# Router front end shared between Scalar and Vector engines, fewer Vector self-waits in routing, later expert weight prefetch, early Ln table touch

A Trainium2 kernel in raw Bass, reviewed for correctness before it was run.

## The reference

~~~python
import math
import jax, jax.numpy as jnp
from jax import lax
import numpy as np
D_MODEL = 1024
BATCH = 1
SEQ = 512
DEPTH = 2
GRID_W = 64
Q_BLOCK = 128
HEAD_DIM = 64
EPS = 1e-6
A_HEADS = 8
A_KV_HEADS = 2
A_GROUP = A_HEADS // A_KV_HEADS
A_WIDTH = A_HEADS * HEAD_DIM
A_KV_WIDTH = A_KV_HEADS * HEAD_DIM
ROPE_THETA = 10000.0
B_WIDTH = D_MODEL // 2
B_GROUPS = 8
CONV_WIDTH = 31
EVEN_IN = A_WIDTH + 2 * A_KV_WIDTH + 2 * B_WIDTH
EVEN_MIX = A_WIDTH + B_WIDTH
C_HEADS = 8
C_HEAD_DIM = D_MODEL // (2 * C_HEADS)
C_WIDTH = 2 * C_HEADS * C_HEAD_DIM
ODD_IN = 3 * C_WIDTH
REL_BUCKETS = 32
REL_MAX_DIST = 128
MOE_GROUPS = 4
MOE_PER_GROUP = 8
MOE_EXPERTS = MOE_GROUPS * MOE_PER_GROUP
MOE_TOPK = 2
MOE_HIDDEN = 512
MOE_BLOCK = 128
N_EVEN = (DEPTH + 1) // 2
N_ODD = DEPTH // 2
kernel_name = 'hybrid_gqa_conformer_diffattn_hmoe_encoder'
def _rmsnorm(x, g, eps=EPS):
    xf = x.astype(jnp.float32)
    y = xf * lax.rsqrt(jnp.mean(xf * xf, axis=-1, keepdims=True) + eps)
    return (y * g.astype(jnp.float32)).astype(x.dtype)
def _rope_1d(x, pos):
    m = x.shape[-1] // 2
    inv = ROPE_THETA ** (-jnp.arange(m, dtype=jnp.float32) / m)
    ang = pos.astype(jnp.float32)[:, None] * inv[None, :]
    cos = jnp.cos(ang)[:, None, :]
    sin = jnp.sin(ang)[:, None, :]
    xf = x.astype(jnp.float32)
    x1, x2 = xf[..., :m], xf[..., m:]
    return jnp.concatenate([x1 * cos - x2 * sin, x2 * cos + x1 * sin], axis=-1).astype(x.dtype)
def _grid_positions(seq_len):
    rows = seq_len // GRID_W
    r, c = jnp.meshgrid(jnp.arange(rows, dtype=jnp.int32), jnp.arange(GRID_W, dtype=jnp.int32), indexing='ij')
    return r.reshape(-1), c.reshape(-1)
def _axial_rope(x, row, col):
    half = x.shape[-1] // 2
    return jnp.concatenate([_rope_1d(x[..., :half], row), _rope_1d(x[..., half:], col)], axis=-1)
def _t5_bucket(rel):
    nb = REL_BUCKETS // 2
    max_exact = nb // 2
    ret = jnp.where(rel > 0, nb, 0).astype(jnp.int32)
    n = jnp.abs(rel)
    nf = jnp.maximum(n, 1).astype(jnp.float32)
    large = max_exact + (jnp.log(nf / max_exact) / math.log(REL_MAX_DIST / max_exact) * (nb - max_exact)).astype(jnp.int32)
    large = jnp.minimum(large, nb - 1)
    return ret + jnp.where(n < max_exact, n, large)
def _gqa_axial(q, k, v, q_norm, k_norm):
    B, S = q.shape[0], q.shape[1]
    row, col = _grid_positions(S)
    q = _axial_rope(_rmsnorm(q, q_norm), row, col)
    k = _axial_rope(_rmsnorm(k, k_norm), row, col)
    nb = S // Q_BLOCK
    qb = q.reshape(B, nb, Q_BLOCK, A_KV_HEADS, A_GROUP, HEAD_DIM).transpose(1, 0, 3, 4, 2, 5)
    kt = k.transpose(0, 2, 1, 3)
    vt = v.transpose(0, 2, 1, 3)
    scale = HEAD_DIM ** -0.5
    def block(qblk):
        s = jnp.einsum('bkgqd,bksd->bkgqs', qblk, kt, preferred_element_type=jnp.float32) * scale
        p = jax.nn.softmax(s, axis=-1)
        return jnp.einsum('bkgqs,bksd->bkgqd', p.astype(vt.dtype), vt)
    o = lax.map(block, qb)
    return o.transpose(1, 0, 4, 2, 3, 5).reshape(B, S, A_WIDTH)
def _conformer_conv(u, conv_w, conv_b, gn_g, gn_b):
    B, S = u.shape[0], u.shape[1]
    a, gate = jnp.split(u, 2, axis=-1)
    h = a * jax.nn.sigmoid(gate)
    h = lax.conv_general_dilated(h, conv_w[:, None, :].astype(h.dtype), window_strides=(1,),
                                 padding=[(CONV_WIDTH // 2, CONV_WIDTH // 2)],
                                 dimension_numbers=('NWC', 'WIO', 'NWC'),
                                 feature_group_count=B_WIDTH) + conv_b.astype(h.dtype)
    hf = h.reshape(B, S, B_GROUPS, B_WIDTH // B_GROUPS).astype(jnp.float32)
    mu = jnp.mean(hf, axis=-1, keepdims=True)
    var = jnp.mean(jnp.square(hf - mu), axis=-1, keepdims=True)
    hn = ((hf - mu) * lax.rsqrt(var + 1e-5)).reshape(B, S, B_WIDTH)
    hn = hn * gn_g.astype(jnp.float32) + gn_b.astype(jnp.float32)
    return jax.nn.silu(hn).astype(u.dtype)
def _even_mixer(h, w_in, q_norm, k_norm, conv_w, conv_b, gn_g, gn_b, w_out):
    B, S, _ = h.shape
    z = h @ w_in
    q, k, v, u = jnp.split(z, [A_WIDTH, A_WIDTH + A_KV_WIDTH, A_WIDTH + 2 * A_KV_WIDTH], axis=-1)
    ya = _gqa_axial(q.reshape(B, S, A_HEADS, HEAD_DIM), k.reshape(B, S, A_KV_HEADS, HEAD_DIM),
                    v.reshape(B, S, A_KV_HEADS, HEAD_DIM), q_norm, k_norm)
    yb = _conformer_conv(u, conv_w, conv_b, gn_g, gn_b)
    return jnp.concatenate([ya, yb], axis=-1) @ w_out
def _diff_attention(h, w_in, lq1, lk1, lq2, lk2, subln, w_out, rel_bias, layer_idx):
    B, S, _ = h.shape
    z = h @ w_in
    q, k, v = jnp.split(z, 3, axis=-1)
    q = q.reshape(B, S, C_HEADS, 2, C_HEAD_DIM)
    k = k.reshape(B, S, C_HEADS, 2, C_HEAD_DIM)
    v = v.reshape(B, S, C_HEADS, 2 * C_HEAD_DIM)
    lam_init = 0.8 - 0.6 * math.exp(-0.3 * layer_idx)
    lam = (jnp.exp(jnp.sum(lq1.astype(jnp.float32) * lk1.astype(jnp.float32)))
           - jnp.exp(jnp.sum(lq2.astype(jnp.float32) * lk2.astype(jnp.float32))) + lam_init)
    nb = S // Q_BLOCK
    qb = q.reshape(B, nb, Q_BLOCK, C_HEADS, 2, C_HEAD_DIM).transpose(1, 0, 3, 4, 2, 5)
    kt = k.transpose(0, 2, 3, 1, 4)
    vt = v.transpose(0, 2, 1, 3)
    kpos = jnp.arange(S, dtype=jnp.int32)
    scale = C_HEAD_DIM ** -0.5
    def block(args):
        qblk, i = args
        qpos = i * Q_BLOCK + jnp.arange(Q_BLOCK, dtype=jnp.int32)
        bias = rel_bias[_t5_bucket(kpos[None, :] - qpos[:, None])]
        bias = bias.astype(jnp.float32).transpose(2, 0, 1)
        s = jnp.einsum('bhcqd,bhcsd->bhcqs', qblk, kt, preferred_element_type=jnp.float32) * scale
        p = jax.nn.softmax(s + bias[None, :, None], axis=-1)
        a = p[:, :, 0] - lam * p[:, :, 1]
        return jnp.einsum('bhqs,bhsd->bhqd', a.astype(vt.dtype), vt)
    o = lax.map(block, (qb, jnp.arange(nb, dtype=jnp.int32)))
    o = o.transpose(1, 0, 3, 2, 4).reshape(B, S, C_HEADS, 2 * C_HEAD_DIM)
    o = _rmsnorm(o, subln, 1e-5) * (1.0 - lam_init)
    return o.reshape(B, S, C_WIDTH) @ w_out
def _hier_moe(h, w_group, b_group, w_expert, b_expert, w1, w3, w2):
    B, S, D = h.shape
    N = B * S
    xt = h.reshape(N, D)
    pg = jax.nn.softmax((xt @ w_group).astype(jnp.float32) + b_group.astype(jnp.float32), axis=-1)
    g_val, g_idx = lax.top_k(pg, 1)
    g_val, g_idx = g_val[:, 0], g_idx[:, 0]
    el = ((xt @ w_expert).astype(jnp.float32) + b_expert.astype(jnp.float32)).reshape(N, MOE_GROUPS, MOE_PER_GROUP)
    el_g = el[jnp.arange(N), g_idx]
    pe = jax.nn.softmax(el_g, axis=-1)
    e_val, e_idx = lax.top_k(pe, MOE_TOPK)
    gate = g_val[:, None] * e_val / jnp.sum(e_val, axis=-1, keepdims=True)
    expert_id = g_idx[:, None] * MOE_PER_GROUP + e_idx
    A = N * MOE_TOPK
    flat_e = expert_id.reshape(-1).astype(jnp.int32)
    flat_w = gate.reshape(-1)
    flat_tok = jnp.arange(A, dtype=jnp.int32) // MOE_TOPK
    order = jnp.argsort(flat_e)
    se = flat_e[order]
    counts = jnp.bincount(flat_e, length=MOE_EXPERTS).astype(jnp.int32)
    pcounts = (counts + MOE_BLOCK - 1) // MOE_BLOCK * MOE_BLOCK
    starts = jnp.cumsum(counts) - counts
    pends = jnp.cumsum(pcounts)
    pstarts = pends - pcounts
    dest = pstarts[se] + (jnp.arange(A, dtype=jnp.int32) - starts[se])
    P = A + MOE_EXPERTS * MOE_BLOCK
    n_blk = P // MOE_BLOCK
    buf_tok = jnp.full((P,), N, dtype=jnp.int32).at[dest].set(flat_tok[order])
    buf_w = jnp.zeros((P,), dtype=h.dtype).at[dest].set(flat_w[order].astype(h.dtype))
    blk_e = jnp.minimum(jnp.searchsorted(pends, jnp.arange(n_blk, dtype=jnp.int32) * MOE_BLOCK, side='right'),
                        MOE_EXPERTS - 1).astype(jnp.int32)
    xb = xt.at[buf_tok].get(mode='fill', fill_value=0).reshape(n_blk, MOE_BLOCK, D)
    def expert_block(args):
        xblk, e = args
        return (jax.nn.silu(xblk @ w1[e]) * (xblk @ w3[e])) @ w2[e]
    yb = lax.map(expert_block, (xb, blk_e)).reshape(P, D)
    y = jnp.zeros((N, D), dtype=h.dtype).at[buf_tok].add(yb * buf_w[:, None], mode='drop')
    return y.reshape(B, S, D)
def setup_inputs(seed: int = 0) -> dict:
    key = jax.random.key(seed)
    ks = jax.random.split(key, 32)
    f32 = jnp.float32
    def nrm(k, shape, scale):
        return jax.random.normal(k, shape, f32) * scale
    def gain(k, shape):
        return 1.0 + 0.02 * jax.random.normal(k, shape, f32)
    D = D_MODEL
    return {
        'x': jax.random.normal(ks[0], (BATCH, SEQ, D), f32),
        'norm_mix': gain(ks[1], (DEPTH, D)),
        'norm_ffn': gain(ks[2], (DEPTH, D)),
        'norm_final': gain(ks[3], (D,)),
        'ev_w_in': nrm(ks[4], (N_EVEN, D, EVEN_IN), D ** -0.5),
        'ev_q_norm': gain(ks[5], (N_EVEN, HEAD_DIM)),
        'ev_k_norm': gain(ks[6], (N_EVEN, HEAD_DIM)),
        'ev_conv_w': nrm(ks[7], (N_EVEN, CONV_WIDTH, B_WIDTH), CONV_WIDTH ** -0.5),
        'ev_conv_b': nrm(ks[8], (N_EVEN, B_WIDTH), 0.02),
        'ev_gn_g': gain(ks[9], (N_EVEN, B_WIDTH)),
        'ev_gn_b': nrm(ks[10], (N_EVEN, B_WIDTH), 0.02),
        'ev_w_out': nrm(ks[11], (N_EVEN, EVEN_MIX, D), EVEN_MIX ** -0.5),
        'od_w_in': nrm(ks[12], (N_ODD, D, ODD_IN), D ** -0.5),
        'od_lam_q1': nrm(ks[13], (N_ODD, C_HEAD_DIM), 0.1),
        'od_lam_k1': nrm(ks[14], (N_ODD, C_HEAD_DIM), 0.1),
        'od_lam_q2': nrm(ks[15], (N_ODD, C_HEAD_DIM), 0.1),
        'od_lam_k2': nrm(ks[16], (N_ODD, C_HEAD_DIM), 0.1),
        'od_subln': gain(ks[17], (N_ODD, 2 * C_HEAD_DIM)),
        'od_w_out': nrm(ks[18], (N_ODD, C_WIDTH, D), C_WIDTH ** -0.5),
        'rel_bias': nrm(ks[19], (REL_BUCKETS, C_HEADS), 0.5),
        'moe_w_group': nrm(ks[20], (DEPTH, D, MOE_GROUPS), D ** -0.5),
        'moe_b_group': nrm(ks[21], (DEPTH, MOE_GROUPS), 0.01),
        'moe_w_expert': nrm(ks[22], (DEPTH, D, MOE_EXPERTS), D ** -0.5),
        'moe_b_expert': nrm(ks[23], (DEPTH, MOE_EXPERTS), 0.01),
        'moe_w1': nrm(ks[24], (DEPTH, MOE_EXPERTS, D, MOE_HIDDEN), D ** -0.5),
        'moe_w3': nrm(ks[25], (DEPTH, MOE_EXPERTS, D, MOE_HIDDEN), D ** -0.5),
        'moe_w2': nrm(ks[26], (DEPTH, MOE_EXPERTS, MOE_HIDDEN, D), MOE_HIDDEN ** -0.5),
    }
def reference(x, norm_mix, norm_ffn, norm_final, ev_w_in, ev_q_norm, ev_k_norm, ev_conv_w, ev_conv_b,
              ev_gn_g, ev_gn_b, ev_w_out, od_w_in, od_lam_q1, od_lam_k1, od_lam_q2, od_lam_k2, od_subln,
              od_w_out, rel_bias, moe_w_group, moe_b_group, moe_w_expert, moe_b_expert, moe_w1, moe_w3, moe_w2):
    for l in range(DEPTH):
        h = _rmsnorm(x, norm_mix[l])
        if l % 2 == 0:
            j = l // 2
            x = x + _even_mixer(h, ev_w_in[j], ev_q_norm[j], ev_k_norm[j], ev_conv_w[j], ev_conv_b[j],
                                ev_gn_g[j], ev_gn_b[j], ev_w_out[j])
        else:
            j = l // 2
            x = x + _diff_attention(h, od_w_in[j], od_lam_q1[j], od_lam_k1[j], od_lam_q2[j], od_lam_k2[j],
                                    od_subln[j], od_w_out[j], rel_bias, l)
        h = _rmsnorm(x, norm_ffn[l])
        x = x + _hier_moe(h, moe_w_group[l], moe_b_group[l], moe_w_expert[l], moe_b_expert[l],
                          moe_w1[l], moe_w3[l], moe_w2[l])
    return _rmsnorm(x, norm_final)
_drawn_inputs = setup_inputs
def setup_inputs(seed=0):
    import zlib
    import numpy as np
    out = dict(_drawn_inputs(seed))
    spreads = {}
    factors = {'norm_final': 9.07,
     'ev_q_norm': 5.047,
     'ev_k_norm': 4.614,
     'moe_b_group': 15.189,
     'od_subln': 3.725,
     'moe_b_expert': 2.721}
    for name, (base, spread) in spreads.items():
        noise = np.random.default_rng([zlib.crc32(name.encode()), seed]).standard_normal(out[name].shape)
        drawn = base * np.exp(spread * noise) if base else spread * noise
        out[name] = __import__('jax').numpy.asarray(drawn.astype(out[name].dtype))
    for name, factor in factors.items():
        out[name] = (out[name] * factor).astype(out[name].dtype)
    return out
~~~

## The kernel before

This version passed the check below.

Parts that the change does not touch are left out, as marked.

~~~python
import math
P = 128
T, D = 512, 1024
TT, KD = T // P, D // P
DEPTH = 2
HD = 64
A_HEADS, A_KV = 8, 2
A_HEADS_PER_KV = A_HEADS // A_KV
CONV_W = 31
C_HEADS = 8
NG, NPG, NE = 4, 8, 32
FH = 512
FK = FH // P
HH = FH // 2
SLOT = 64
NBLK = NE + 2 * T // SLOT
RING = 3
LAM_INIT = 0.8 - 0.6 * math.exp(-0.3 * 1)
NB_L0, NB_L1 = 6, 8
REL = 1024
RB_W = T + 3 * P
C_COLS = {}
# ... lines 23 to 28 left out
C_W = _at
P_COLS = {}
# ... lines 31 to 36 left out
P_W = _at
def build(nc, x, consts, params, bucket, norm_final, ev_w_in, ev_w_out, od_w_in, od_w_out, w1, w3, w2, out):
# ... lines 39 to 43 left out
    ALU, ACT, AX = mybir.AluOpType, mybir.ActivationFunctionType, mybir.AxisListType.X
    ctx = ExitStack()
    with ctx:
# ... lines 47 to 60 left out
        KB = 1024
        ctx.enter_context(nc.sbuf_tensor("arena", [P, (nc.sbuf_usable_end - base) // 4 - 64], F32))
# ... lines 63 to 65 left out
        rows_at = small_at + 8 * KB
        ring_at = rows_at + 16 * KB
        tail_at = ring_at + 144 * KB
        tail_size = nc.sbuf_usable_end - tail_at
        X = keep.take("X", [P, TT, D])
        CT = keep.take("CT", [P, C_W])
        PR = keep.take("PR", [P, P_W])
        stats = keep.take("stats", [P, 16])
        lamt = keep.take("lamt", [P, 8])
        def cst(name):
            a, w = C_COLS[name]
            return CT[:, a:a + w]
        def par(name):
            a, w = P_COLS[name]
            return PR[:, a:a + w]
        rows = Region(rows_at, 16 * KB)
        HN = rows.take("HN", [P, TT, D])
        PT = Region(rows_at, 16 * KB).take("PT", [P, 2, TT, T])
        ropetmp = Region(rows_at, 16 * KB).take("ropetmp", [P, TT, 640])
# ... lines 85 to 99 left out
        YG = Region(ring_at + 96 * KB, 32 * KB).take("YG", [P, 2 * TT, D])
# ... lines 101 to 157 left out
        OH = sm.take("OH", [P, TT, 2, NE])
# ... lines 159 to 174 left out
        B = [ctx.enter_context(nc.psum_tensor(f"bank{i}", [P, 512], F32)) for i in range(8)]
        hn_dram = [nc.dram_tensor(f"hn_dram{l}", (T, D), F32, kind="Internal").ap() for l in range(DEPTH)]
        y_dram = [nc.dram_tensor(f"y_dram{l}", (NBLK * SLOT, D), F32, kind="Internal").ap() for l in range(DEPTH)]
        skew_dram = nc.dram_tensor("skew_dram", (8, P, REL), F32, kind="Internal").ap()
        def sem(name):
            return ctx.enter_context(nc.semaphore(name))
# ... lines 181 to 198 left out
        s_rs = [sem("s_rs0"), sem("s_rs1")]
        s_pn = [sem("s_pn0"), sem("s_pn1")]
        s_tr = [sem("s_tr0"), sem("s_tr1")]
        s_pt = [sem("s_pt0"), sem("s_pt1")]
        s_o = [sem("s_o0"), sem("s_o1")]
        s_cathi = [sem("s_cathi0"), sem("s_cathi1")]
        s_cat = [sem("s_cat0"), sem("s_cat1")]
        s_ps2, s_kz, s_kzz, s_wb = sem("s_ps2"), sem("s_kz"), sem("s_kzz"), [sem("s_wb0"), sem("s_wb1")]
        s_osb, s_osq, s_ms, s_ors, s_on = (sem(n) for n in ("s_osb", "s_osq", "s_ms", "s_ors", "s_on"))
        s_oln, s_orms = sem("s_oln"), sem("s_orms")
        s_mix = [sem("s_mix0"), sem("s_mix1")]
        def sems2(name):
            return [sem(f"{name}_{l}") for l in range(DEPTH)]
        s_hnst, s_lgps, s_lgT, s_lgtr, s_rt, s_M, s_gexp, s_rank, s_cnt, s_nb, s_bst, s_sel, s_idx, s_tabs = (
            sem(n) for n in ("s_hnst", "s_lgps", "s_lgT", "s_lgtr", "s_rt", "s_M", "s_gexp", "s_rank", "s_cnt", "s_nb", "s_bst",
                             "s_sel", "s_idx", "s_tabs"))
        s_w13 = [[sem(f"s_w13_{l}_{s}") for s in range(RING)] for l in range(DEPTH)]
        s_w2 = [[sem(f"s_w2_{l}_{s}") for s in range(RING)] for l in range(DEPTH)]
        s_icol, s_xg, s_xtr, s_xT, s_g1, s_sg, s_h, s_htr, s_hT, s_g2, s_yev, s_yst = (
# ... lines 218 to 229 left out
        FEATURE_MAJOR = {1, 2, 3, 6, 7, 8, 9}
# ... lines 231 to 242 left out
        def split_hi(act, G, k):
# ... lines 244 to 251 left out
            elif G >= 1:
                act.wait_ge(s_gdone, 4 * G)
            act.activation(whi[:, u % 4, 0:w], raw[:, c % 2, k % 4, 0:w], ACT.Copy).then_inc(s_uhi, 1)
        def split_lo(dve, G, k):
            raw, whi, wlo = stage(G)
# ... lines 257 to 259 left out
            dve.tensor_tensor(wlo[:, u % 4, 0:w], raw[:, c % 2, k % 4, 0:w],
                              whi[:, u % 4, 0:w].bitcast(F32), ALU.subtract).then_inc(s_ulo, 1)
        def dense(pe, G, hi, lo, after=None, chunk=None):
            _, whi, wlo = stage(G)
            w = groups[G][2]
# ... lines 265 to 293 left out
        DVE_CHUNKS = 2
# ... lines 295 to 301 left out
        def _(sp):
# ... lines 303 to 307 left out
            sp.wait_ge(s_line, 2)
            sp.dma_start(skew_dram, line[:, :].unsqueeze(1).broadcast_to([8, P, REL])).then_inc(s_line_st, 16)
            load_group(sp, 1)
            def load_w13(l, s, e):
# ... lines 312 to 319 left out
            for l in range(DEPTH):
# ... lines 321 to 325 left out
                else:
# ... lines 327 to 335 left out
                    for h in range(2, C_HEADS):
                        sp.wait_ge(s_mx[1], 8 * (h - 1))
                        load_bias(sp, h)
                    load_group(sp, NB_L0 + NB_L1 - 1)
                sp.wait_ge(s_gdone, 4 * (NB_L0 if l == 0 else NB_L0 + NB_L1))
                if l == 1:
                    load_w13(1, 0, 0)
                load_w2(l, 0, 0)
                load_w13(l, 1, 1)
                load_w2(l, 1, 1)
                load_w13(l, 2, 2)
                sp.wait_ge(s_lgps, l + 1)
                load_w2(l, 2, 2)
                sp.wait_ge(s_bst, 2 * l + 2)
                def refill(s, e):
                    done = sp.snap(sp.value_load(blkI[0:1, slice(e - 2, e - 1) if isinstance(e, int) else bass.ds(e - 2, 1)],
                                                 min_val=1, max_val=NBLK))
                    sp.wait_ge(s_g1[l], done * 2)
                    load_w13(l, s, e)
                    sp.wait_ge(s_g2[l], done)
                    load_w2(l, s, e)
                with sp.Fori(1, NE // RING) as i:
# ... lines 358 to 362 left out
            sp.wait_ge(s_g2[1], tot)
            sp.dma_start(gfin[:, :], norm_final.rearrange("(a d) -> a d", a=1).broadcast_to([P, D])).then_inc(s_gfin, 16)
            sp.wait_ge(s_out, 16 * TT)
        @block.tensor
        def _(pe):
            ident = cst("ident")
            pe.wait_ge(s_const, 32)
            pe.wait_ge(s_bkt, 16)
            for j in range(2):
                pe.matmul(B[j][0:8, :], par("relb")[0:32, :], bkt[:, j * 512:j * 512 + 512], start=True, stop=True
                          ).then_inc(s_line_mm, 1)
            pe.wait_ge(s_line, 2)
            def transposes(i):
                for k in range(KD):
                    for t in range(TT):
                        if k == 0:
                            pe.wait_ge(s_hn, TT * i + t + 1)
                        last = pe.transpose(B[k][:, t * P:t * P + P], HN[:, t, k * P:k * P + P], ident)
                    last.then_inc(s_htps, 1)
            def mixer0():
                transposes(0)
                pe.wait_ge(s_lo, KD)
                def kv_transposes():
                    for j in range(2):
                        pe.wait_ge(s_kvT, j + 1)
                        for t in range(TT):
                            last = pe.transpose(B[6 + j][:, t * P:t * P + P], kvT[:, j, t * P:t * P + P], ident)
                        last.then_inc(s_kvtr, 1)
                for G in range(4):
# ... lines 392 to 400 left out
                N = A_HEADS * TT
# ... lines 402 to 427 left out
                def group_mean(c):
# ... lines 429 to 432 left out
                    if c >= 1:
                        pe.wait_ge(s_gcen, c)
                    pe.matmul(B[6][:, :], cst("blk64"), sg0[:, c, :], start=True, stop=True).then_inc(s_gmean, 1)
                def group_variance(c):
                    pe.wait_ge(s_gsq, c + 1)
                    if c >= 1:
                        pe.wait_ge(s_grs, c)
                    pe.matmul(B[7][:, :], cst("blk64"), P0[:, c % 2, :], start=True, stop=True).then_inc(s_gvar, 1)
                    if c < 3:
                        group_mean(c + 1)
                group_mean(0)
                dense(pe, 4, hi0, lo0, {c: (lambda c=c: group_variance(c)) for c in range(4)}, s_cat[0])
                dense(pe, 5, hi0, lo0)
            def mixer1():
                transposes(2)
                pe.wait_ge(s_lo, 3 * KD)
                for G in range(NB_L0, NB_L0 + 6):
                    dense(pe, G, hi1, lo1)
                pe.wait_ge(s_gfree[0], 4 * 5)
                pe.wait_ge(s_gfree[1], 4 * 5)
                def mean_squares(h):
                    pe.wait_ge(s_osq, h + 1)
                    if h >= 1:
                        pe.wait_ge(s_ors, h)
                    pe.matmul(B[7][:, :], cst("mean128"), osq[:, :], start=True, stop=True).then_inc(s_ms, 1)
                N = C_HEADS * TT
                for n in range(N + 4):
# ... lines 460 to 481 left out
                        for kt in range(TT):
                            last = pe.matmul(B[6][:, :], v1[:, kt, h * P:h * P + P], PT[:, h % 2, kt, :],
                                             start=kt == 0, stop=kt == TT - 1)
                        last.then_inc(s_o[1], 1)
                    if n >= 9 and n % TT == 1:
                        mean_squares((n - 9) // TT)
                dense(pe, 12, hi1, lo1, {1: lambda: mean_squares(C_HEADS - 1)}, s_cat[1])
                dense(pe, 13, hi1, lo1)
            def router(l):
                transposes(2 * l + 1)
                pe.wait_ge(s_lo, (2 * l + 2) * KD)
                w = par("wr").rearrange("p (l k n) -> p l k n", l=DEPTH, k=KD)
                for k in range(KD):
                    last = pe.matmul(B[0][0:NG + NE, :], w[:, l, k, :], hTf[:, k, :], start=k == 0, stop=k == KD - 1)
                last.then_inc(s_lgps, 1)
                pe.wait_ge(s_lgT, l + 1)
                for t in range(TT):
                    last = pe.transpose(B[1][:, t * 64:t * 64 + NG + NE], logT[:, t * P:t * P + P], ident[0:NG + NE, 0:NG + NE])
                last.then_inc(s_lgtr, 1)
                pe.wait_ge(s_M, l + 1)
                pe.wait_ge(s_cbf, 3)
                for t in range(TT):
                    for u in range(t + 1):
                        last = pe.matmul(B[2][:, t * NE:t * NE + NE], cbf[:, 0 if u == t else 1, :], Mb[:, u, :],
# ... lines 506 to 516 left out
            def experts(l):
# ... lines 518 to 527 left out
                def expert(e, s, use):
# ... lines 529 to 531 left out
                    with pe.Fori(b0, b1) as b:
# ... lines 533 to 540 left out
                        for c in range(2):
                            pe.wait_ge(s_h[l], 2 * b + c + 1)
                            hidden_transposes(c).then_inc(s_htr[l], 1)
                            if c == 0:
                                pe.wait_ge(s_xg[l], 16 * b + 32)
                                row_transposes().then_inc(s_xtr[l], 1)
                                pe.wait_ge(s_w2[l][s], 16 * use)
# ... lines 548 to 553 left out
                        last.then_inc(s_g2[l], 1)
                pe.wait_ge(s_xg[l], 16)
                row_transposes().then_inc(s_xtr[l], 1)
                with pe.Fori(0, NE // RING) as i:
# ... lines 558 to 566 left out
        @block.scalar
        def _(act):
            act.wait_ge(s_const, 32)
            for j in range(2):
                act.wait_ge(s_line_mm, j + 1)
                act.activation(line[:, j * 512:j * 512 + 512], B[j][0:8, :], ACT.Copy).then_inc(s_line, 1)
            act.wait_ge(s_lam, 2)
            act.activation(lamt[:, 2:4], lamt[:, 0:2], ACT.Exp).then_inc(s_lam, 1)
            def rms(i, ready):
                for t in range(TT):
                    act.wait_ge(*ready(t))
                    act.activation(HN[:, t, :], X[:, t, :], ACT.Square, accum_out=stats[:, t:t + 1]).then_inc(s_sq, 1)
                act.wait_ge(s_sq, (TT + 1) * i + TT)
                act.activation(stats[:, 4:8], stats[:, 0:4], ACT.Ln, scale=1.0 / D, bias=cst("eps6")).then_inc(s_sq, 1)
                act.wait_ge(s_sq, (TT + 1) * (i + 1))
                act.activation(stats[:, 8:12], stats[:, 4:8], ACT.Exp, scale=-0.5).then_inc(s_rstd, 1)
            def mixer_input(i, l, hi):
                for k in range(KD):
                    act.wait_ge(s_htps, KD * i + k + 1)
                    act.activation(hi[:, k, :], B[k][:, :], ACT.Copy, scale=par("nmix")[:, l * KD + k:l * KD + k + 1]
                                   ).then_inc(s_hi, 1)
            def splits(G, middle=None, second=None, ks=range(KD)):
                for k in ks:
                    split_hi(act, G, k)
# ... lines 591 to 598 left out
            def mixer0():
# ... lines 600 to 603 left out
                def kv():
                    for a in range(2):
                        act.wait_ge(s_gdone, 4 + 2 * a + 2)
                        act.activation(kvT[:, a, :], B[4 + a][:, :], ACT.Copy).then_inc(s_kvT, 1)
                splits(2, kv)
                act.wait_ge(s_gfree[0], 4)
                act.wait_ge(s_gfree[1], 4)
                act.activation(ropetmp[:, :, :], zqk[:, :, :], ACT.Square).then_inc(s_zsq, 1)
                def head_rstd():
                    act.wait_ge(s_zss, 1)
                    act.activation(ssq[:, :], ssq[:, :], ACT.Ln, scale=1.0 / HD, bias=cst("eps6")).then_inc(s_zsq, 1)
                    act.wait_ge(s_zsq, 2)
                    act.activation(ssq[:, :], ssq[:, :], ACT.Exp, scale=-0.5).then_inc(s_zrs, 1)
                splits(3, lambda: evacuate(2, lambda a, b: act.activation(sg0[:, a, :], b[:, :], ACT.Sigmoid)), head_rstd)
                for j in range(4):
                    if j == 0:
                        act.wait_ge(s_y0, 32)
                    act.wait_ge(s_qktr, j + 1)
                    act.activation(qT0[:, j, :], B[j][:, :], ACT.Copy).then_inc(s_qk, 1)
                act.wait_ge(s_qktr, 5)
                act.wait_ge(s_gfree[1], 8)
                def product(i):
# ... lines 626 to 630 left out
                    else:
                        ins = act.activation(ctmp[:, i % 4, :], hpad[:, c, w:w + T], ACT.Copy, scale=conv_w[:, c, w:w + 1])
                    ins.then_inc(s_cprod, 1)
                N = A_HEADS * TT
                for n in range(N + 3):
# ... lines 636 to 644 left out
                    if m >= 0:
# ... lines 646 to 649 left out
                        act.activation(PT[:, h % 2, :, qt * P:qt * P + P], B[2 + m % 2][:, :].rearrange("p (k q) -> p k q", k=TT),
                                       ACT.Copy).then_inc(s_pt[0], 1)
                        if m % 8 == 0 and m > 0 or m == N - 1:
                            j = (m - 1) // 8
                            act.wait_ge(s_o[0], j + 1)
                            act.activation(hi0[:, j, :], B[4 + j % 2][:, :], ACT.Copy).then_inc(s_cathi[0], 1)
                splits(4, ks=range(4))
                for c in range(4):
# ... lines 658 to 661 left out
                    act.wait_ge(s_gvar, c + 1)
                    act.activation(hpad[:, c, 0:T], B[7][:, :], ACT.Ln, bias=cst("eps5")).then_inc(s_grs, 1)
                for c in range(4):
                    act.wait_ge(s_grs, c + 1)
                    act.activation(hpad[:, c, 0:T], hpad[:, c, 0:T], ACT.Exp, scale=-0.5).then_inc(s_gnr, 1)
                for c in range(4):
                    act.wait_ge(s_gnr, 4 + c + 1)
                    act.activation(hpad[:, c, 0:T], sg0[:, c, :], ACT.Silu, scale=par("gng")[:, c:c + 1],
                                   bias=par("gnb")[:, c:c + 1]).then_inc(s_gy, 1)
                    act.wait_ge(s_gy, c + 1)
                    act.activation(hi0[:, 4 + c, :], hpad[:, c, 0:T], ACT.Copy).then_inc(s_cathi[0], 1)
                splits(4, ks=range(4, KD))
                splits(5)
            def mixer1():
# ... lines 676 to 691 left out
                N = C_HEADS * TT
                for n in range(N + 9):
# ... lines 694 to 699 left out
                    if 0 <= m < N:
# ... lines 701 to 704 left out
                        act.activation(PT[:, h % 2, :, qt * P:qt * P + P], B[4 + m % 2][:, :].rearrange("p (k q) -> p k q", k=TT),
                                       ACT.Copy).then_inc(s_pt[1], 1)
                    if n >= 8 and n % TT == 0:
                        h = (n - 8) // TT
                        if h < C_HEADS:
                            if h >= 3:
                                act.wait_ge(s_cat[1], h - 2)
                            act.wait_ge(s_o[1], h + 1)
                            act.activation(osb[:, h % 3, :], B[6][:, :], ACT.Copy).then_inc(s_osb, 1)
                            if h >= 1:
                                act.wait_ge(s_ms, h)
# ... lines 716 to 719 left out
                    if n >= 10 and n % TT == 2:
# ... lines 721 to 723 left out
                        act.wait_ge(s_ms, h + 1)
                        act.activation(msum[:, h % 2, :], B[7][:, :], ACT.Copy).then_inc(s_ors, 1)
                        if h % 2:
                            act.wait_ge(s_ors, h + 1)
                            act.activation(msum[:, :, :], msum[:, :, :], ACT.Ln, bias=cst("eps5")).then_inc(s_oln, 1)
                            act.wait_ge(s_oln, h // 2 + 1)
                            act.activation(msum[:, :, :], msum[:, :, :], ACT.Exp, scale=-0.5).then_inc(s_orms, 1)
                    if n >= 16 and n % (2 * TT) == 0:
                        for h in range((n - 16) // TT, (n - 16) // TT + 2):
                            act.wait_ge(s_on, h + 1)
                            act.activation(hi1[:, h, :], osb[:, h % 3, :], ACT.Copy, scale=lamt[:, 7:8]).then_inc(s_cathi[1], 1)
                splits(12, ks=range(4, KD))
                splits(13)
            def router(l):
                i = 2 * l + 1
                rms(i, lambda t: (s_mix[l], t + 1 + TT))
                act.wait_ge(s_lgps, l + 1)
                act.activation(logT[:, :], B[0][0:NG + NE, :], ACT.Copy).then_inc(s_lgT, 1)
                act.wait_ge(s_rt, 2 * l + 1)
                act.activation(r4[:, 8:12, :].rearrange("p a b -> p (a b)"), g8[:, :, 0:4], ACT.Exp).then_inc(s_gexp, 1)
                act.wait_ge(s_rt, 2 * l + 2)
                act.activation(r4[:, 5, :], r4[:, 4, :], ACT.Exp).then_inc(s_gexp, 1)
            def experts(l):
                act.wait_ge(s_bst, 2 * l + 2)
                tot = act.snap(act.value_load(blkI[0:1, NE:NE + 1], min_val=NE, max_val=NBLK))
                act.activation(r4[:, 11, :], r4[:, 4, :], ACT.Copy).then_inc(s_yev[l], 1)
                act.activation(r4[:, 10, :], r4[:, 4, :], ACT.Copy).then_inc(s_yst[l], 1)
                y = y_dram[l].rearrange("(b s) d -> b s d", s=SLOT)
                with act.Fori(0, tot) as b:
# ... lines 753 to 760 left out
                    act.wait_ge(s_yst[l], 32 * b + 1)
                    act.activation(ysb[:, :], B[3][:, :], ACT.Copy).then_inc(s_yev[l], 1)
                    act.wait_ge(s_yev[l], b + 2)
                    for j in range(2):
# ... lines 765 to 775 left out
        def _(dve):
            dve.wait_ge(s_const, 32)
            lp = par("lam").rearrange("p (j d) -> p j d", j=4)
            for j in range(2):
                dve.tensor_tensor_reduce(out=(ssum, rsum)[j][:, :], in0=lp[:, 2 * j, :], in1=lp[:, 2 * j + 1, :], scale=1.0, scalar=0.0,
                                         op0=ALU.mult, op1=ALU.add, accum_out=lamt[:, j:j + 1]).then_inc(s_lam, 1)
            dve.wait_ge(s_lam, 3)
            dve.tensor_tensor(lamt[:, 4:5], lamt[:, 2:3], lamt[:, 3:4], ALU.subtract).then_inc(s_lam, 1)
            dve.wait_ge(s_lam, 4)
            dve.tensor_scalar(lamt[:, 5:6], lamt[:, 4:5], LAM_INIT, None, ALU.add).then_inc(s_lam, 1)
            dve.tensor_scalar(lamt[:, 7:8], par("subln"), 1.0 - LAM_INIT, None, ALU.mult).then_inc(s_lam, 1)
            for j, name in enumerate(("tri", "ones", "triexp")):
                w = C_COLS[name][1]
                dve.tensor_copy(cbf[:, j, 0:w], cst(name)).then_inc(s_cbf, 1)
            def normalise(i):
                dve.wait_ge(s_rstd, i + 1)
                for t in range(TT):
                    dve.tensor_scalar(HN[:, t, :], X[:, t, :], stats[:, 8 + t:9 + t], None, ALU.mult).then_inc(s_hn, 1)
            def mixer_input(i, l, hi, lo):
                for k in range(KD):
                    dve.wait_ge(s_hi, KD * (i // 2) + k + 1)
                    dve.scalar_tensor_tensor(out=lo[:, k, :], in0=B[k][:, :], scalar=par("nmix")[:, l * KD + k:l * KD + k + 1],
                                             in1=hi[:, k, :].bitcast(F32), op0=ALU.mult, op1=ALU.subtract).then_inc(s_lo, 1)
            def splits(G, middle=None, then=None, ks=range(KD)):
                for k in ks:
                    split_lo(dve, G, k)
# ... lines 802 to 809 left out
            def add_residual(l, half):
                G = (4, 12)[l] + half
# ... lines 812 to 816 left out
            def mixer0():
# ... lines 818 to 822 left out
                def conv(n):
                    for _ in range(n):
# ... lines 825 to 834 left out
                        else:
                            ins = dve.scalar_tensor_tensor(out=sg0[:, c, :], in0=hpad[:, c, w:w + T], scalar=conv_w[:, c, w:w + 1],
                                                           in1=sg0[:, c, :], op0=ALU.mult, op1=ALU.add)
                        ins.then_inc(s_conv if w < CONV_W - 1 else s_convd, 1)
                        taps_done[0] += 1
                splits(2)
# ... lines 841 to 868 left out
                N = A_HEADS * TT
# ... lines 870 to 877 left out
                for n in range(N):
                    dve.wait_ge(s_s[0], n + 1)
                    dve.reduce_max(mx[:, n:n + 1], B[n % 2][:, :], AX).then_inc(s_mx[0], 1)
                    dve.wait_ge(s_mx[0], n + 1)
                    dve.tensor_scalar(nmx[:, n:n + 1], mx[:, n:n + 1], -HD ** -0.5, None, ALU.mult).then_inc(s_nmx[0], 1)
                    conv(2)
                    if n >= 1:
# ... lines 885 to 904 left out
            def mixer1():
# ... lines 906 to 914 left out
                N = C_HEADS * TT
                def difference(m):
# ... lines 917 to 919 left out
                    dve.wait_ge(s_rs[1], 2 * m + 1)
                    dve.tensor_scalar(rsum[:, i + 1:i + 2], rsum[:, i + 1:i + 2], lamt[:, 5:6], None, ALU.mult).then_inc(s_rs[1], 1)
                    dve.wait_ge(s_rs[1], 2 * m + 2)
                    dve.tensor_scalar(Pm[:, m % 2, 1, :], Pm[:, m % 2, 1, :], rsum[:, i + 1:i + 2], None, ALU.mult).then_inc(s_ps2, 1)
                    dve.wait_ge(s_ps2, m + 1)
                    if m >= 2:
# ... lines 926 to 942 left out
                for n in range(N):
# ... lines 944 to 954 left out
                    dve.wait_ge(s_mx[1], 2 * n + 2)
                    dve.tensor_scalar(nmx[:, 2 * n:2 * n + 2], mx[:, 2 * n:2 * n + 2], -1.0, None, ALU.mult).then_inc(s_nmx[1], 1)
                    if n >= 1:
                        difference(n - 1)
# ... lines 959 to 962 left out
                        splits(12, ks=range(4))
                    heads(n)
                splits(12, ks=range(4, KD))
                splits(13)
                add_residual(1, 0)
                add_residual(1, 1)
            def router(l):
                i = 2 * l + 1
                normalise(i)
                for k in range(KD):
                    dve.wait_ge(s_htps, KD * i + k + 1)
                    dve.tensor_scalar(hTf[:, k, :], B[k][:, :], par("nffn")[:, l * KD + k:l * KD + k + 1], None, ALU.mult
                                      ).then_inc(s_lo, 1)
                step = [0]
                s_v = s_mv[l]
                def link(ins):
                    step[0] += 1
                    ins.then_inc(s_v, 1)
                    dve.wait_ge(s_v, step[0])
                link(dve.memset(g8[:, :, :], -3.0e38))
                dve.wait_ge(s_lgtr, l + 1)
                lgp = B[1][:, 0:TT * 64].rearrange("p (t n) -> p t n", t=TT)[:, :, 0:NG + NE]
                br = par("br").rearrange("p (l n) -> p l n", l=DEPTH)[:, l, :].unsqueeze(1).broadcast_to([P, TT, NG + NE])
                link(dve.tensor_tensor(lg[:, :, :], lgp, br, ALU.add))
                link(dve.tensor_copy(g8[:, :, 0:NG], lg[:, :, 0:NG]))
                for t in range(TT):
                    link(dve.max(gm[:, t, :], g8[:, t, :]))
                    link(dve.max_index(gi[:, t, :], gm[:, t, :], g8[:, t, :]))
                gf = r4[:, 0, :]
                link(dve.tensor_copy(gf, gi[:, :, 0]))
                dve.tensor_tensor(g8[:, :, 0:NG], lg[:, :, 0:NG], gm[:, :, 0:1].broadcast_to([P, TT, NG]), ALU.subtract
                                  ).then_inc(s_rt, 1)
                it = cst("iota")
                link(dve.tensor_tensor(ohg[:, :, :], it[:, 0:NG].unsqueeze(1).broadcast_to([P, TT, NG]), bcast(gf, NG), ALU.is_equal))
                for t in range(TT):
                    link(dve.tensor_tensor(elw[:, t, :, :], lg[:, t, NG:NG + NE].rearrange("p (g e) -> p g e", g=NG),
                                           bcast(ohg[:, t, :], NPG), ALU.mult))
                for t in range(TT):
                    link(dve.tensor_reduce(elg[:, t, :], elw[:, t, :, :].rearrange("p g e -> p e g"), AX, ALU.add))
                for t in range(TT):
                    link(dve.max(em[:, t, :], elg[:, t, :]))
                    link(dve.max_index(ei[:, t, :], em[:, t, :], elg[:, t, :]))
                link(dve.tensor_copy(eid[:, :, :], ei[:, :, 0:2]))
                dve.tensor_tensor(r4[:, 4, :], em[:, :, 1], em[:, :, 0], ALU.subtract).then_inc(s_rt, 1)
                link(dve.scalar_tensor_tensor(out=eid[:, :, :], in0=bcast(gf, 2), scalar=float(NPG), in1=eid[:, :, :],
                                              op0=ALU.mult, op1=ALU.add))
                for j in range(2):
                    link(dve.tensor_tensor(OH[:, :, j, :], it[:, 0:NE].unsqueeze(1).broadcast_to([P, TT, NE]),
                                           bcast(eid[:, :, j], NE), ALU.is_equal))
                dve.tensor_tensor(Mb[:, :, :], OH[:, :, 0, :], OH[:, :, 1, :], ALU.add).then_inc(s_M, 1)
                dve.wait_ge(s_gexp, 2 * l + 1)
                link(dve.tensor_reduce(r4[:, 1, :], r4[:, 8:12, :].rearrange("p a b -> p (a b)").rearrange("p (t g) -> p t g", t=TT), AX, ALU.add))
                link(dve.reciprocal(r4[:, 2, :], r4[:, 1, :]))
                dve.wait_ge(s_gexp, 2 * l + 2)
                link(dve.tensor_scalar(r4[:, 6, :], r4[:, 5, :], 1.0, None, ALU.add))
                link(dve.reciprocal(r4[:, 7, :], r4[:, 6, :]))
                link(dve.tensor_tensor(wgt[:, :, 0], r4[:, 7, :], r4[:, 2, :], ALU.mult))
                link(dve.tensor_tensor(wgt[:, :, 1], wgt[:, :, 0], r4[:, 5, :], ALU.mult))
                dve.wait_ge(s_rank, l + 1)
                rp = B[2][:, 0:TT * NE].rearrange("p (t e) -> p t e", t=TT)
                for j in range(2):
                    link(dve.tensor_tensor(pk[:, :, j, :], OH[:, :, j, :], rp, ALU.mult))
                link(dve.tensor_reduce(rk[:, 0, :], pk[:, :, :, :].rearrange("p t j e -> p (t j) e"), AX, ALU.add))
                dve.wait_ge(s_cnt, 2 * l + 1)
                link(dve.tensor_copy(nbk[:, 0:1], B[3][0:NE, 0:1]))
                link(dve.tensor_tensor(nbk[:, 1:8], nbk[:, 0:1].broadcast_to([NE, 7]), cst("thr")[0:NE, :], ALU.is_gt))
                link(dve.tensor_reduce(nbk[:, 8:9], nbk[:, 1:8], AX, ALU.add))
                link(dve.tensor_scalar(nbk[:, 9:10], nbk[:, 8:9], 1.0, None, ALU.add))
                dve.tensor_copy(nbb[:, :], nbk[:, 9:10].broadcast_to([NE, P])).then_inc(s_nb, 1)
                dve.wait_ge(s_cnt, 2 * l + 2)
                dve.tensor_copy(blkI[:, :], B[4][0:1, 0:NE + 1]).then_inc(s_bst, 1)
# ... lines 1034 to 1042 left out
                                              op0=ALU.mult, op1=ALU.add))
                link(dve.scalar_tensor_tensor(out=rk[:, 5, :], in0=rk[:, 3, :], scalar=float(SLOT), in1=rk[:, 4, :],
                                              op0=ALU.mult, op1=ALU.add))
                link(dve.tensor_copy(sloti[:, :], rk[:, 5, :]))
                dve.tensor_tensor(slotsel[:, :, :], it.unsqueeze(1).broadcast_to([P, 8, SLOT]), bcast(rk[:, 4, :], SLOT), ALU.is_equal)
                link(dve.tensor_tensor(blksel[:, :, :], it[:, 0:NBLK + 1].unsqueeze(1).broadcast_to([P, 8, NBLK + 1]), bcast(rk[:, 3, :], NBLK + 1), ALU.is_equal))
                for t in range(TT):
                    last = dve.tensor_scalar(blksel[:, 2 * t:2 * t + 2, :], blksel[:, 2 * t:2 * t + 2, :], cst("tok")[:, t:t + 1], None, ALU.mult)
                    if t < TT - 1:
                        link(last)
                last.then_inc(s_sel, 1)
                dve.wait_ge(s_idx, l + 1)
                dve.tensor_copy(idxI[:, :], B[5][0:SLOT, 0:NBLK + 1]).then_inc(s_tabs, 1)
                dve.wait_ge(s_hnst, 16 * l + 16)
                link(dve.memset(xg2[SLOT:P, 0:P], 0.0))
                link(dve.memset(hh2[SLOT:P, 0:P], 0.0))
                link(dve.memset(hh2[SLOT:P, 2 * P:3 * P], 0.0))
                dve.memset(r4[:, 3, :], 0.0).then_inc(s_xT[l], 1)
            def experts(l):
# ... lines 1062 to 1074 left out
            def combine(l):
                for t in range(TT):
                    for j in range(2):
# ... lines 1078 to 1080 left out
                        dve.scalar_tensor_tensor(out=X[:, t, :], in0=YG[:, 2 * t + j, :], scalar=wgt[:, t, j:j + 1], in1=X[:, t, :],
                                                 op0=ALU.mult, op1=ALU.add).then_inc(s_mo[l], 1)
            for l in range(DEPTH):
                (mixer0, mixer1)[l]()
# ... lines 1085 to 1093 left out
        def _(pool):
# ... lines 1095 to 1103 left out
            for j, g in enumerate(("qn", "kn")):
                pool.tensor_tensor(gc[:, j, :, :], cst("ropec").rearrange("p (t d) -> p t d", t=TT),
                                   par(g).unsqueeze(1).broadcast_to([P, TT, HD]), ALU.mult).then_inc(s_tab, 1)
                sv = cst("ropes").rearrange("p (t h two s) -> p t h two s", t=TT, two=2, s=16)
                ov = gs[:, j, :, :].rearrange("p t (h two s) -> p t h two s", two=2, s=16)
# ... lines 1109 to 1123 left out
            for i, (w, c) in enumerate(pool_taps):
# ... lines 1125 to 1130 left out
                last = w == CONV_W - 1
                pool.tensor_tensor(sg0[:, c, :], sg0[:, c, :], ctmp[:, i % 4, :], ALU.add).then_inc(s_convp if last else s_cadd, 1)
            def experts(l):
                pool.wait_ge(s_hn, (2 * l + 2) * TT)
                pool.dma_start(hn_dram[l].rearrange("(t p) d -> p t d", p=P), HN[:, :, :]).then_inc(s_hnst, 16)
                pool.wait_ge(s_tabs, l + 1)
                tot = pool.snap(pool.value_load(blkI[0:1, NE:NE + 1], min_val=NE, max_val=NBLK))
                pool.wait_ge(s_hnst, 16 * l + 16)
                more = pool.snap(tot + 1)
                with pool.Fori(0, more) as b:
                    pool.wait_ge(s_xT[l], b + 1)
                    pool.tensor_copy(icol[:, :], idxI[:, bass.ds(b, 1)]).then_inc(s_icol[l], 1)
                    pool.wait_ge(s_hnst, 16 * l + 16)
                    pool.wait_ge(s_icol[l], b + 1)
                    pool.indirect_dma_start(out=xg2[0:SLOT, :], out_offset=None, in_=hn_dram[l],
                                            in_offset=bass.IndirectOffsetOnAxis(ap=icol[:, :], axis=0)).then_inc(s_xg[l], 16)
                pool.wait_ge(s_yst[l], 32 * tot + 1)
                pool.tensor_tensor(icol2[:, :], CT[:, 0:1], CT[:, 0:1], ALU.mult).then_inc(s_all, 1)
# ... lines 1149 to 1165 left out
def shape_constants():
# ... lines 1167 to 1185 left out
    ang = np.concatenate([np.tile((tok // 64)[:, None] * inv, 2), np.tile((tok % 64)[:, None] * inv, 2)], axis=1)
    sign = np.tile(np.repeat([-1.0, 1.0], 16), 2)
# ... lines 1188 to 1216 left out
def kernel(**inputs):
# ... lines 1218 to 1228 left out
    args = [nc.dram_tensor(n, a.shape, mybir.dt.from_np(a.dtype), kind="ExternalInput").ap() for n, a in arrays.items()]
    args.append(nc.dram_tensor("out_dram", (1, T, D), mybir.dt.float32, kind="ExternalOutput").ap())
# ... lines 1231 to 1234 left out
~~~

## The change

The change shortens the serial path from the FFN norm to the first expert block. The router's transposed activations are evacuated by the Scalar engine (odd chunks) and the Vector engine (even chunks), and the logit matmuls are interleaved with the transposes two chunks behind. Independent Vector instructions in the routing arithmetic now count on the semaphore and only the last of each batch waits. Some weight prefetches wait for the row store and the first gather, so those DMAs are not queued behind weights, and a dummy `Ln` at the start of `rms` brings in the activation table early.

~~~diff
--- before.py
+++ after.py
@@ -71,8 +71,9 @@
         CT = keep.take("CT", [P, C_W])
         PR = keep.take("PR", [P, P_W])
         stats = keep.take("stats", [P, 16])
         lamt = keep.take("lamt", [P, 8])
+        tabw = keep.take("tabw", [P, 1])
         def cst(name):
             a, w = C_COLS[name]
             return CT[:, a:a + w]
         def par(name):
@@ -204,8 +205,9 @@
         s_cathi = [sem("s_cathi0"), sem("s_cathi1")]
         s_cat = [sem("s_cat0"), sem("s_cat1")]
         s_ps2, s_kz, s_kzz, s_wb = sem("s_ps2"), sem("s_kz"), sem("s_kzz"), [sem("s_wb0"), sem("s_wb1")]
         s_osb, s_osq, s_ms, s_ors, s_on = (sem(n) for n in ("s_osb", "s_osq", "s_ms", "s_ors", "s_on"))
+        s_hfa, s_hfd = sem("s_hfa"), sem("s_hfd")
         s_oln, s_orms = sem("s_oln"), sem("s_orms")
         s_mix = [sem("s_mix0"), sem("s_mix1")]
         def sems2(name):
             return [sem(f"{name}_{l}") for l in range(DEPTH)]
@@ -341,11 +343,13 @@
                 if l == 1:
                     load_w13(1, 0, 0)
                 load_w2(l, 0, 0)
                 load_w13(l, 1, 1)
+                sp.wait_ge(s_hnst, 16 * l + 16)
                 load_w2(l, 1, 1)
                 load_w13(l, 2, 2)
                 sp.wait_ge(s_lgps, l + 1)
+                sp.wait_ge(s_xg[l], 16)
                 load_w2(l, 2, 2)
                 sp.wait_ge(s_bst, 2 * l + 2)
                 def refill(s, e):
                     done = sp.snap(sp.value_load(blkI[0:1, slice(e - 2, e - 1) if isinstance(e, int) else bass.ds(e - 2, 1)],
@@ -371,15 +375,17 @@
             for j in range(2):
                 pe.matmul(B[j][0:8, :], par("relb")[0:32, :], bkt[:, j * 512:j * 512 + 512], start=True, stop=True
                           ).then_inc(s_line_mm, 1)
             pe.wait_ge(s_line, 2)
-            def transposes(i):
+            def transposes(i, after=None):
                 for k in range(KD):
                     for t in range(TT):
                         if k == 0:
                             pe.wait_ge(s_hn, TT * i + t + 1)
                         last = pe.transpose(B[k][:, t * P:t * P + P], HN[:, t, k * P:k * P + P], ident)
                     last.then_inc(s_htps, 1)
+                    if after and k in after:
+                        after[k]()
             def mixer0():
                 transposes(0)
                 pe.wait_ge(s_lo, KD)
                 def kv_transposes():
@@ -444,9 +450,9 @@
                 dense(pe, 4, hi0, lo0, {c: (lambda c=c: group_variance(c)) for c in range(4)}, s_cat[0])
                 dense(pe, 5, hi0, lo0)
             def mixer1():
                 transposes(2)
-                pe.wait_ge(s_lo, 3 * KD)
+                pe.wait_ge(s_lo, 2 * KD)
                 for G in range(NB_L0, NB_L0 + 6):
                     dense(pe, G, hi1, lo1)
                 pe.wait_ge(s_gfree[0], 4 * 5)
                 pe.wait_ge(s_gfree[1], 4 * 5)
@@ -487,14 +493,15 @@
                         mean_squares((n - 9) // TT)
                 dense(pe, 12, hi1, lo1, {1: lambda: mean_squares(C_HEADS - 1)}, s_cat[1])
                 dense(pe, 13, hi1, lo1)
             def router(l):
-                transposes(2 * l + 1)
-                pe.wait_ge(s_lo, (2 * l + 2) * KD)
                 w = par("wr").rearrange("p (l k n) -> p l k n", l=DEPTH, k=KD)
-                for k in range(KD):
-                    last = pe.matmul(B[0][0:NG + NE, :], w[:, l, k, :], hTf[:, k, :], start=k == 0, stop=k == KD - 1)
-                last.then_inc(s_lgps, 1)
+                def logits(k):
+                    pe.wait_ge(s_hfa if k % 2 else s_hfd, KD // 2 * l + k // 2 + 1)
+                    return pe.matmul(B[0][0:NG + NE, :], w[:, l, k, :], hTf[:, k, :], start=k == 0, stop=k == KD - 1)
+                transposes(2 * l + 1, {k: (lambda k=k: logits(k - 2)) for k in range(2, KD)})
+                logits(KD - 2)
+                logits(KD - 1).then_inc(s_lgps, 1)
                 pe.wait_ge(s_lgT, l + 1)
                 for t in range(TT):
                     last = pe.transpose(B[1][:, t * 64:t * 64 + NG + NE], logT[:, t * P:t * P + P], ident[0:NG + NE, 0:NG + NE])
                 last.then_inc(s_lgtr, 1)
@@ -572,8 +579,9 @@
                 act.activation(line[:, j * 512:j * 512 + 512], B[j][0:8, :], ACT.Copy).then_inc(s_line, 1)
             act.wait_ge(s_lam, 2)
             act.activation(lamt[:, 2:4], lamt[:, 0:2], ACT.Exp).then_inc(s_lam, 1)
             def rms(i, ready):
+                act.activation(tabw[:, 0:1], cst("eps6"), ACT.Ln)
                 for t in range(TT):
                     act.wait_ge(*ready(t))
                     act.activation(HN[:, t, :], X[:, t, :], ACT.Square, accum_out=stats[:, t:t + 1]).then_inc(s_sq, 1)
                 act.wait_ge(s_sq, (TT + 1) * i + TT)
@@ -736,8 +744,11 @@
                 splits(13)
             def router(l):
                 i = 2 * l + 1
                 rms(i, lambda t: (s_mix[l], t + 1 + TT))
+                for k in range(1, KD, 2):
+                    act.wait_ge(s_htps, KD * i + k + 1)
+                    act.activation(hTf[:, k, :], B[k][:, :], ACT.Copy, scale=par("nffn")[:, l * KD + k:l * KD + k + 1]).then_inc(s_hfa, 1)
                 act.wait_ge(s_lgps, l + 1)
                 act.activation(logT[:, :], B[0][0:NG + NE, :], ACT.Copy).then_inc(s_lgT, 1)
                 act.wait_ge(s_rt, 2 * l + 1)
                 act.activation(r4[:, 8:12, :].rearrange("p a b -> p (a b)"), g8[:, :, 0:4], ACT.Exp).then_inc(s_gexp, 1)
@@ -968,14 +979,17 @@
                 add_residual(1, 1)
             def router(l):
                 i = 2 * l + 1
                 normalise(i)
-                for k in range(KD):
+                for k in range(0, KD, 2):
                     dve.wait_ge(s_htps, KD * i + k + 1)
                     dve.tensor_scalar(hTf[:, k, :], B[k][:, :], par("nffn")[:, l * KD + k:l * KD + k + 1], None, ALU.mult
-                                      ).then_inc(s_lo, 1)
+                                      ).then_inc(s_hfd, 1)
                 step = [0]
                 s_v = s_mv[l]
+                def count(ins):
+                    step[0] += 1
+                    ins.then_inc(s_v, 1)
                 def link(ins):
                     step[0] += 1
                     ins.then_inc(s_v, 1)
                     dve.wait_ge(s_v, step[0])
@@ -985,30 +999,32 @@
                 br = par("br").rearrange("p (l n) -> p l n", l=DEPTH)[:, l, :].unsqueeze(1).broadcast_to([P, TT, NG + NE])
                 link(dve.tensor_tensor(lg[:, :, :], lgp, br, ALU.add))
                 link(dve.tensor_copy(g8[:, :, 0:NG], lg[:, :, 0:NG]))
                 for t in range(TT):
-                    link(dve.max(gm[:, t, :], g8[:, t, :]))
-                    link(dve.max_index(gi[:, t, :], gm[:, t, :], g8[:, t, :]))
+                    (link if t == TT - 1 else count)(dve.max(gm[:, t, :], g8[:, t, :]))
+                for t in range(TT):
+                    (link if t == TT - 1 else count)(dve.max_index(gi[:, t, :], gm[:, t, :], g8[:, t, :]))
                 gf = r4[:, 0, :]
                 link(dve.tensor_copy(gf, gi[:, :, 0]))
                 dve.tensor_tensor(g8[:, :, 0:NG], lg[:, :, 0:NG], gm[:, :, 0:1].broadcast_to([P, TT, NG]), ALU.subtract
                                   ).then_inc(s_rt, 1)
                 it = cst("iota")
                 link(dve.tensor_tensor(ohg[:, :, :], it[:, 0:NG].unsqueeze(1).broadcast_to([P, TT, NG]), bcast(gf, NG), ALU.is_equal))
                 for t in range(TT):
-                    link(dve.tensor_tensor(elw[:, t, :, :], lg[:, t, NG:NG + NE].rearrange("p (g e) -> p g e", g=NG),
+                    (link if t == TT - 1 else count)(dve.tensor_tensor(elw[:, t, :, :], lg[:, t, NG:NG + NE].rearrange("p (g e) -> p g e", g=NG),
                                            bcast(ohg[:, t, :], NPG), ALU.mult))
                 for t in range(TT):
-                    link(dve.tensor_reduce(elg[:, t, :], elw[:, t, :, :].rearrange("p g e -> p e g"), AX, ALU.add))
-                for t in range(TT):
-                    link(dve.max(em[:, t, :], elg[:, t, :]))
-                    link(dve.max_index(ei[:, t, :], em[:, t, :], elg[:, t, :]))
+                    (link if t == TT - 1 else count)(dve.tensor_reduce(elg[:, t, :], elw[:, t, :, :].rearrange("p g e -> p e g"), AX, ALU.add))
+                for t in range(TT):
+                    (link if t == TT - 1 else count)(dve.max(em[:, t, :], elg[:, t, :]))
+                for t in range(TT):
+                    (link if t == TT - 1 else count)(dve.max_index(ei[:, t, :], em[:, t, :], elg[:, t, :]))
                 link(dve.tensor_copy(eid[:, :, :], ei[:, :, 0:2]))
                 dve.tensor_tensor(r4[:, 4, :], em[:, :, 1], em[:, :, 0], ALU.subtract).then_inc(s_rt, 1)
                 link(dve.scalar_tensor_tensor(out=eid[:, :, :], in0=bcast(gf, 2), scalar=float(NPG), in1=eid[:, :, :],
                                               op0=ALU.mult, op1=ALU.add))
                 for j in range(2):
-                    link(dve.tensor_tensor(OH[:, :, j, :], it[:, 0:NE].unsqueeze(1).broadcast_to([P, TT, NE]),
+                    (link if j else count)(dve.tensor_tensor(OH[:, :, j, :], it[:, 0:NE].unsqueeze(1).broadcast_to([P, TT, NE]),
                                            bcast(eid[:, :, j], NE), ALU.is_equal))
                 dve.tensor_tensor(Mb[:, :, :], OH[:, :, 0, :], OH[:, :, 1, :], ALU.add).then_inc(s_M, 1)
                 dve.wait_ge(s_gexp, 2 * l + 1)
                 link(dve.tensor_reduce(r4[:, 1, :], r4[:, 8:12, :].rearrange("p a b -> p (a b)").rearrange("p (t g) -> p t g", t=TT), AX, ALU.add))
@@ -1020,9 +1036,9 @@
                 link(dve.tensor_tensor(wgt[:, :, 1], wgt[:, :, 0], r4[:, 5, :], ALU.mult))
                 dve.wait_ge(s_rank, l + 1)
                 rp = B[2][:, 0:TT * NE].rearrange("p (t e) -> p t e", t=TT)
                 for j in range(2):
-                    link(dve.tensor_tensor(pk[:, :, j, :], OH[:, :, j, :], rp, ALU.mult))
+                    (link if j else count)(dve.tensor_tensor(pk[:, :, j, :], OH[:, :, j, :], rp, ALU.mult))
                 link(dve.tensor_reduce(rk[:, 0, :], pk[:, :, :, :].rearrange("p t j e -> p (t j) e"), AX, ALU.add))
                 dve.wait_ge(s_cnt, 2 * l + 1)
                 link(dve.tensor_copy(nbk[:, 0:1], B[3][0:NE, 0:1]))
                 link(dve.tensor_tensor(nbk[:, 1:8], nbk[:, 0:1].broadcast_to([NE, 7]), cst("thr")[0:NE, :], ALU.is_gt))
@@ -1048,9 +1064,9 @@
                 link(dve.tensor_tensor(blksel[:, :, :], it[:, 0:NBLK + 1].unsqueeze(1).broadcast_to([P, 8, NBLK + 1]), bcast(rk[:, 3, :], NBLK + 1), ALU.is_equal))
                 for t in range(TT):
                     last = dve.tensor_scalar(blksel[:, 2 * t:2 * t + 2, :], blksel[:, 2 * t:2 * t + 2, :], cst("tok")[:, t:t + 1], None, ALU.mult)
                     if t < TT - 1:
-                        link(last)
+                        count(last)
                 last.then_inc(s_sel, 1)
                 dve.wait_ge(s_idx, l + 1)
                 dve.tensor_copy(idxI[:, :], B[5][0:SLOT, 0:NBLK + 1]).then_inc(s_tabs, 1)
                 dve.wait_ge(s_hnst, 16 * l + 16)
~~~

## The check

The check is the build for the chip, then a run in the instruction-level simulator with its race detector on. The run must end, and the outputs must be finite and agree with the reference within bounds. The ways it can end:

A. it passes
B. a data race: two accesses to the same memory (SBUF, PSUM or DRAM) that nothing orders, a PSUM bank conflict among them
C. a semaphore race: a wait that different increments can meet, or an increment or clear that is not ordered with a wait and can change what the wait sees
D. deadlock or hang: instructions wait on each other for ever, whether the build finds the cycle, the simulator stops, or the run times out
E. NaN or inf turns up in an output or on the way
F. wrong values: finite, but they differ from the reference by more than the check allows
G. a read of memory that was never written or still holds another tile's data, or an access out of bounds
H. the build refuses the kernel: no space, an operand or instruction that the hardware rules do not allow, or a check of the builder such as low-precision accumulation
I. the chip stops the program with an error

## The review, before the run

**Logit matmuls against the transposes (most rewritten).**
- `transposes` fills `B[k]` and increments `s_htps`. From k=2 it calls `logits(k - 2)`, which accumulates into `B[0]`.
- `B[0]` first holds chunk 0. `logits(0)` waits for `s_hfd` at 4l+1, which Vector raises only after reading `B[0]` into `hTf[:, 0, :]`, so the overwrite is ordered.
- The transposes between accumulation steps write `B[3]` to `B[7]`, so they do not touch the open group.
- `KD // 2 * l + k // 2 + 1` gives 4l+1 to 4l+4 for both k=0,2,4,6 and k=1,3,5,7. Each engine makes four increments per layer, on its own semaphore.
- No cycle: `logits(j)` needs only the evacuation of chunk j, which needs `s_htps` at 8i+j+1, and that transpose precedes it in PE order. Scalar has already finished `rms` by then.
- Later PE writes to `B[1]` to `B[5]` follow `logits(6)` and `logits(7)`, which together wait for all eight evacuations.

**`hTf` now has two writers.**
- Scalar waits for the same `s_htps` values as Vector did. Those follow PE's wait on all four `s_hn`, which follows every earlier Vector instruction. Scalar thus inherits the ordering Vector had against older users of that memory.
- `load_w2(l, 2, 2)` still waits for `s_lgps`, raised by the last logit matmul after all writes and reads of `hTf`.
- `ACT.Copy` with a per-partition scale already appears in `mixer_input`. It is the same fp32 product, and k is accumulated in the same order.

**`s_lo`.** Router increments are gone. The mixers add 8 each, so `pe.wait_ge(s_lo, 2 * KD)` in `mixer1` is exact, and the router's old wait is removed. An unseen wait with an old count would hang, but every visible one agrees.

**Prefetch waits.**
- `s_hnst` at 16l+16 comes from Pool's store, which needs only `s_hn`.
- `s_xg[l]` at 16 comes from the first gather, which needs `s_tabs`, `s_hnst` and the `s_xT` increment at the end of Vector's router. None of these waits for the delayed loads. Slot 0's `w2` and slot 1's `w13` are issued before the first new wait.
- The second gather needs `s_xT` at 2. That follows PE's transposes, which wait for `s_xg` at 16. Increments of two gathers cannot mix to satisfy the SP wait.
- Delaying a load cannot create an earlier overwrite, and SP order per slot is unchanged.

**`link` to `count`.**
- `count` still advances `step` and `s_v`, so totals stay the same.
- All four `max` results finish before `max_index`. The `elw`, `elg`, `em` and `ei` batches each end in `link` before their consumer.
- `OH` and `pk` use disjoint j slices, with a wait after j=1. `blksel` slices are disjoint, preceded by a `link`, and published by `s_sel` on the last one.
- The Vector engine page of the Trainium skill says a same-engine read-after-write needs a semaphore. Every such pair keeps one.

**`tabw`.** It is written only by Scalar and never read. Repeated writes are separated by the `s_sq` increments and waits inside `rms`. Its input `eps6` is loaded before `act.wait_ge(s_const, 32)` passes, and Ln(1e-6) is about -13.8, so it is finite. It needs one more word in `keep`, whose size is not shown; two more semaphores are unlikely to exhaust those a kernel can allocate.

**Least trust.** The unseen room in `keep` and any unseen `s_lo` wait deserve the least trust. The visible synchronisation closes.

Chances: A 0.88, B 0.03, C 0.01, D 0.03, E 0.005, F 0.01, G 0.01, H 0.02, I 0.005.

Forecast: A

## The result

The version passed the check.

## Which parts matter

Each of these was run through the same check:

- the change without its part at lines 382 to 496 (from `def mixer0():`) of the kernel before: deadlocked ("DeadlockException: Deadlock detected! / simulate(): machine quiescent with 55 timeline(s) still parked — deadlock: /   core 0 I-1531: parked on DeviceAcquire { device: Engine { engine: PE, component: WAIT_STAGE }, role: OTHER, parts: DeviceParts { mask: 65535, mode: 0 } }")

## Why

**The counts on `s_lo` and the PE rewrite (a run decides).** After the change Vector's router increments `s_hfd` and Scalar's `s_hfa`. Only `mixer_input` still raises `s_lo`, 8 per layer, so `mixer1` may ask for 16 and no more: `pe.wait_ge(s_lo, 2 * KD)`.

The run without the part at lines 382 to 496 puts back the old Tensor code while the new Vector and Scalar code stays. It deadlocked. By count, the first wait that cannot be met is the router's old `pe.wait_ge(s_lo, (2 * l + 2) * KD)` at l=0. It asks for 16, and 8 have been made.

In code order the waiter on Tensor stands before `s_lgps` and `s_lgtr`. Vector, in its own router, stands at `dve.wait_ge(s_lgtr, l + 1)`. The next `s_lo` increments come in the second mixer, after that wait, so neither side can move. The message shows an instruction parked while acquiring the PE engine's `WAIT_STAGE`; that the router's old wait is what holds it up is inferred from the counts. The old `3 * KD` in `mixer1` would also hang, since only 16 increments exist in all. That edit alone was not run.

**Reuse of `B[0]`.** `logits(0)` starts accumulating into the bank that held chunk 0. `pe.wait_ge(s_hfa if k % 2 else s_hfd, KD // 2 * l + k // 2 + 1)` makes it wait for Vector's read of `B[0]`. Transposes issued between the accumulation steps go to `B[3]` to `B[7]`. Without the wait, Tensor could write a bank Vector is still reading (not run).

**Two semaphores for two writers of `hTf`.** Each is raised by one engine, four times per layer, so a value names a chunk. One shared semaphore would let chunks 0 and 2 from Vector satisfy a wait meant for chunks 0 and 1 (not run).

**`count` in place of `link`.** `count` still advances `step`, so the `link` closing each batch waits for all its members. The `max` calls were moved ahead of all `max_index` calls. Had a batch ended in `count`, the next batch would read results nothing had waited for (not run).

The `blksel` slices differ slightly: three are only counted, and Tensor is told by `last.then_inc(s_sel, 1)`. This leans on Vector finishing in issue order. The version before already leaned on it: `slotsel` carries no increment and is published by later instructions.

**Prefetch waits.** `s_hnst` at 16l+16 and `s_xg[l]` at 16 are raised by DMAs that Pool issues. As far as the code is printed, Pool's waits before them (`s_hn`, `s_tabs`, `s_hnst`, `s_xT`, `s_icol`) do not need the loads placed after the new waits, so no cycle shows there.

**`tabw`.** It is written by Scalar alone, never read, and Ln of the small `eps6` constant is finite.

**Not settled.** No run leaves out the prefetch waits, the `tabw` line or the `count` edits, so their need and their gain are unknown. The memory layout of `hTf` and the code that consumes `s_sel` and `s_xT` are partly left out. That they are sound rests on the pass.

## On a chip

The PSUM page of the Trainium skill says that accesses by two engines to one bank and quadrant at once raise an error, and the ordering read above keeps Vector's read of `B[0]` and the logit matmuls apart; no chip run is shown. The early `Ln` is meant to move an activation table load, but where the loads land and what that saves rests on nothing shown. The order in which Vector results that nothing waits for singly become visible to Tensor behind `s_sel` was accepted by the simulator and not tried on a chip.

## The review in hindsight

The forecast was right. The step that a run bears on was the count on `s_lo`: "The mixers add 8 each, so `pe.wait_ge(s_lo, 2 * KD)` in `mixer1` is exact, and the router's old wait is removed." The review added that a wait left with an old count would hang. The run without the Tensor part shows such a hang.

One step was thinner than it reads. Of `blksel` the review said the slices are "published by `s_sel` on the last one", after noting they are disjoint. Disjointness means the writes need no order among themselves, but says nothing about Tensor reading the first three. That needs Vector to complete in order, which the review did not state. The existing use of `slotsel`, published with no increment of its own in a version that passed, would have supported it.

## What to carry to other kernels

When increments move from one semaphore to another, recount every wait on the old one, including those in later layers with cumulative targets: here the new producers with the old Tensor code deadlocked. When one producer becomes two engines, check that each wait for only part of their increments, where nothing orders the two engines, names a semaphore only one of them raises, and that a reused PSUM bank is written only after its reader has signalled. When waits between same-engine instructions are thinned, check that every read-after-write still has one: the Vector engine page of the Trainium skill reports stale reads without a semaphore.
